# A change to a kernel

A Trainium2 kernel in raw Bass for eight cores. Each change is traced through the code before it is run; then its result is given, and at the end why.

## The inputs

From the reference program:

~~~python
D_MODEL = 1024
BATCH = 8
SEQ = 2048
DEPTH = 1
CTX_LEN = 256
GRID_W = 64
CHUNK = 64
EPS = 1e-6
RET_HEADS = 4
RET_DK = 256
RET_DV = 512
RET_QK = RET_HEADS * RET_DK
RET_V = RET_HEADS * RET_DV
ROPE_THETA = 10000.0
ROPE_FREQS = RET_DK // 4
SSD_INNER = 2 * D_MODEL
SSD_HEADDIM = 64
SSD_HEADS = SSD_INNER // SSD_HEADDIM
SSD_GROUPS = 8
SSD_HPG = SSD_HEADS // SSD_GROUPS
SSD_STATE = 128
SSD_BC = SSD_GROUPS * SSD_STATE
SSD_CONV_W = 5
SSD_CONV_DIM = SSD_INNER + 2 * SSD_BC
SSD_NORM_GROUP = SSD_INNER // SSD_GROUPS
N_BRANCH = 2
IN_SIZES = (RET_QK, RET_QK, RET_V, RET_V, SSD_INNER, SSD_CONV_DIM, 2 * SSD_HEADS, N_BRANCH * D_MODEL)
IN_OFFSETS = tuple(int(o) for o in np.cumsum(IN_SIZES)[:-1])
IN_DIM = int(sum(IN_SIZES))
def setup_inputs(seed: int = 0) -> dict:
    key = jax.random.key(seed)
    ks = jax.random.split(key, 20)
    nrm = lambda k, shape, scale: jax.random.normal(k, shape, jnp.float32) * scale
    x = nrm(ks[0], (BATCH, SEQ, D_MODEL), 1.0)
    c = nrm(ks[1], (BATCH, D_MODEL), 1.0)
    ctx = nrm(ks[2], (BATCH, CTX_LEN, D_MODEL), 1.0)
    c_ctx = nrm(ks[3], (D_MODEL,), 1.0)
    w_mod = nrm(ks[4], (DEPTH, D_MODEL, 3 * D_MODEL), 0.5 * D_MODEL ** -0.5)
    b_mod = nrm(ks[5], (DEPTH, 3 * D_MODEL), 0.02)
    norm_pre_w = 1.0 + nrm(ks[6], (DEPTH, D_MODEL), 0.02)
    norm_post_w = 1.0 + nrm(ks[7], (DEPTH, D_MODEL), 0.02)
    w_in = nrm(ks[8], (DEPTH, D_MODEL, IN_DIM), D_MODEL ** -0.5)
    gamma0 = 1.0 - 2.0 ** (-5.0 - np.arange(RET_HEADS))
    ret_decay = (jnp.asarray(np.log(gamma0 / (1.0 - gamma0)), jnp.float32)[None, None, :]
                 + nrm(ks[9], (DEPTH, 2, RET_HEADS), 0.1))
    ret_gn_w = 1.0 + nrm(ks[10], (DEPTH, RET_V), 0.02)
    ssd_conv_w = nrm(ks[11], (DEPTH, SSD_CONV_W, SSD_CONV_DIM), SSD_CONV_W ** -0.5)
    ssd_conv_b = nrm(ks[12], (DEPTH, SSD_CONV_DIM), 0.02)
    dt0 = jnp.exp(jax.random.uniform(ks[13], (DEPTH, 2, SSD_HEADS), jnp.float32,
                                     float(np.log(1e-3)), float(np.log(1e-1))))
    ssd_dt_bias = dt0 + jnp.log(-jnp.expm1(-dt0))
    ssd_a_log = jnp.log(jax.random.uniform(ks[14], (DEPTH, 2, SSD_HEADS), jnp.float32, 1.0, 16.0))
    ssd_D = 1.0 + nrm(ks[15], (DEPTH, SSD_HEADS), 0.1)
    ssd_norm_w = 1.0 + nrm(ks[16], (DEPTH, SSD_INNER), 0.02)
    w_ret_o = nrm(ks[17], (DEPTH, RET_V, D_MODEL), RET_V ** -0.5)
    w_ssd_o = nrm(ks[18], (DEPTH, SSD_INNER, D_MODEL), SSD_INNER ** -0.5)
    w_out = nrm(ks[19], (DEPTH, D_MODEL, D_MODEL), D_MODEL ** -0.5)
    return {'x': x, 'c': c, 'ctx': ctx, 'c_ctx': c_ctx, 'w_mod': w_mod, 'b_mod': b_mod,
            'norm_pre_w': norm_pre_w, 'norm_post_w': norm_post_w, 'w_in': w_in,
            'ret_decay': ret_decay, 'ret_gn_w': ret_gn_w, 'ssd_conv_w': ssd_conv_w,
            'ssd_conv_b': ssd_conv_b, 'ssd_dt_bias': ssd_dt_bias, 'ssd_a_log': ssd_a_log,
            'ssd_D': ssd_D, 'ssd_norm_w': ssd_norm_w, 'w_ret_o': w_ret_o, 'w_ssd_o': w_ssd_o,
            'w_out': w_out}
~~~

## The kernel

This version passes the check below. Parts that the changes do not touch are left out, as marked.

~~~python
import numpy as np
import ml_dtypes
from contextlib import ExitStack
import concourse.bass as bass
import concourse.mybir as mybir
from concourse.bass_utils import run_bass_kernel_spmd
F32 = mybir.dt.float32
BF16 = mybir.dt.bfloat16
AF = mybir.ActivationFunctionType
ALU = mybir.AluOpType
EPS = 1e-6
NTOK = 2304
# ... lines 13 to 19 left out
def build_program():
# ... lines 21 to 33 left out
    identb_d = din("identb", [128, 128], BF16)
# ... lines 35 to 40 left out
    negm_d = din("negm", [128, 256], BF16)
    identf_d = din("identf", [128, 128])
    out_d = nc.dram_tensor("out", [NLAT, 1024], F32, kind="ExternalOutput").ap()
    yrT_d = nc.dram_tensor("yrT_scr", [2048, NLAT], BF16, kind="Internal").ap()
# ... lines 45 to 53 left out
    with ExitStack() as st:
        def sb(name, shape, dt, stack=st):
            return stack.enter_context(nc.sbuf_tensor(name, list(shape), dt))
        def sem(name):
            return st.enter_context(nc.semaphore(name))
        ps_all = st.enter_context(nc.psum_tensor("ps_all", [128, 4096], F32))
        def bank(i, n=1):
            return ps_all[:, i * 512:(i + n) * 512]
        hT = sb("hT", [128, 8, NTOK], BF16)
        vecs = sb("vecs_s", [128, NV], F32)
        identb = sb("identb_s", [128, 128], BF16)
# ... lines 65 to 69 left out
        s_phase = sem("s_phase")
        def end_phase(e, k):
            e.drain().then_inc(s_phase, 1)
            e.wait_ge(s_phase, 5 * k)
        rw = st.enter_context(ExitStack())
# ... lines 75 to 78 left out
        with ExitStack() as ph:
# ... lines 80 to 107 left out
            def sync_0(e):
                e.dma_start(out=cct[:].rearrange("p a b -> p (a b)"), in_=cct_d[:, :]).then_inc(s_const, 16)
                for dst, src in ((vecs, vecs_d), (identb, identb_d)):
                    e.dma_start(out=dst[:], in_=src[:, :]).then_inc(s_const, 16)
# ... lines 112 to 123 left out
                end_phase(e, 1)
            def scalar_0(e):
                e.wait_ge(s_const, 80)
                e.activation(out=scc[:], in_=cct[:], func=AF.Silu).then_inc(s_scc, 1)
                e.activation(out=nlg[:], in_=rdec[:], func=AF.Exp, scale=-1.0).then_inc(s_nlg, 1)
# ... lines 129 to 135 left out
                for u in range(4):
                    e.wait_ge(s_row, u + 1)
                    e.activation(out=mrow[:, u * 512:(u + 1) * 512], in_=bank(u)[0:2, :], func=AF.Copy).then_inc(s_rowc, 1)
# ... lines 139 to 143 left out
                e.activation(out=wbfR[0][:], in_=wstR[0][:], func=AF.Copy).then_inc(s_castR, 1)
                end_phase(e, 1)
            def vector_0(e):
# ... lines 147 to 158 left out
                e.tensor_tensor(out=modv[:], in0=ps_mod.rearrange("p (a b) -> p a b", b=2),
                                in1=vecs[:, V_BMOD:V_BMOD + 16].unsqueeze(2).broadcast_to([128, 16, 2]), op=ALU.add).then_inc(s_modv, 1)
                e.wait_ge(s_modv, 1)
                e.scalar_tensor_tensor(out=sc1[:], in0=modv[:, 8:16, :], scalar=1.0,
                                       in1=vecs[:, V_NPW:V_NPW + 8].unsqueeze(2).broadcast_to([128, 8, 2]),
# ... lines 164 to 173 left out
                end_phase(e, 1)
            def tensor_0(e):
# ... lines 176 to 182 left out
                for t in range(18):
# ... lines 184 to 186 left out
                    for kc in range(8):
                        ins = e.transpose(pst0[t % 2][:, kc * 128:(kc + 1) * 128], xb0[t % 2][:, kc * 128:(kc + 1) * 128], identb[:])
# ... lines 189 to 195 left out
                end_phase(e, 1)
            def gpsimd_0(e):
                end_phase(e, 1)
# ... lines 199 to 204 left out
        with ExitStack() as ph:
# ... lines 206 to 208 left out
            KT = sb("KT", [128, 2, NTOK], BF16, ph)
            QT = sb("QT", [128, 2, NLAT], BF16, ph)
# ... lines 211 to 215 left out
            S32 = [sb("S32R%d" % d, [128, 1024], F32, ph) for d in range(2)]
# ... lines 217 to 232 left out
            cosb = [ropec[:, 0:32].unsqueeze(2).broadcast_to([128, 32, 64]), ropec[:, 32:96].unsqueeze(1).broadcast_to([128, 32, 64])]
            sinb = [ropec[:, 96:128].unsqueeze(2).broadcast_to([128, 32, 64]), ropec[:, 128:192].unsqueeze(1).broadcast_to([128, 32, 64])]
# ... lines 235 to 254 left out
            s_scp = sem("s_scp")
# ... lines 256 to 309 left out
            def sync_R(e):
# ... lines 311 to 320 left out
                for h in range(4):
# ... lines 322 to 326 left out
                    for c in range(8):
# ... lines 328 to 331 left out
                        dst = yrT_d[h * 512:(h + 1) * 512, 256 * c:256 * c + 256].rearrange("(fc p) t -> p fc t", p=128)
                        e.dma_start(out=dst, in_=yT[n % 2][:]).then_inc(s_yst[n % 2], 16)
                for i in range(2):
                    e.wait_ge(s_yst[i], 16 * 16)
                end_phase(e, 2)
            def scalar_R(e):
                def tables(h):
# ... lines 339 to 343 left out
                    for d in range(2):
                        e.activation(out=t_row[d], in_=rtab[:, 512 + 256 * d:768 + 256 * d], func=AF.Exp, scale=lg[:, 4 * d + h:4 * d + h + 1])
                        e.activation(out=tab[:, 1024 + 2 * d:1026 + 2 * d], in_=rtab[:, 1024 + 2 * d:1026 + 2 * d], func=AF.Exp,
                                     scale=lg[:, 4 * d + h:4 * d + h + 1])
                        e.activation(out=t_g[d], in_=rtab[:, 1028:1029], func=AF.Exp, scale=lg[:, 4 * d + h:4 * d + h + 1])
                    e.wait_ge(s_tmx, h + 1)
                    e.activation(out=tab[:, 0:512], in_=tab[:, 0:512], func=AF.Exp, scale=-1.0).then_inc(s_tab, 1)
                def cast(h, u):
# ... lines 352 to 355 left out
                    e.activation(out=wbf[n % 3][:], in_=wst[n % 2][:], func=AF.Copy).then_inc(s_cast, 1)
                def state_copy(h, d, j):
                    n = 16 * h + 8 * d + j
                    e.wait_ge(s_up, n + 1)
                    if d == 0:
                        dst = Sb[:, 7 - j, :]
                    else:
                        dst = Sf[j % 2][:]
                        if 8 * h + j >= 2:
                            e.wait_ge(s_y, 2 * (8 * h + j - 1))
                    e.activation(out=dst, in_=S32[d][:], func=AF.Copy).then_inc(s_scp, 1)
                def key_evac(h, j):
# ... lines 368 to 370 left out
                    for p in range(2):
                        ins = e.activation(out=Ktm[0][:, t0 + p:t0 + n:2, :], in_=pst[:, 0:n * 256].rearrange("p (t i) -> p t i", i=256)[:, p:n:2, :],
                                           func=AF.Copy, scale=t_kd[0][p])
                    ins.then_inc(s_kf, 1)
                def evac(h, u):
# ... lines 376 to 385 left out
                    if u[0] == "s1" and u[3] < 0:
                        e.activation(out=KT[:, u[2], 0:256], in_=bank(bk)[:, 0:256], func=AF.Copy).then_inc(s_pa, 1)
                    elif u[0] == "s1":
# ... lines 389 to 391 left out
                        e.activation(out=xsb[n % 3][:], in_=bank(bk), func=AF.Copy, scale=1.0 if u[1] == "k" else 1.0 / 16.0).then_inc(s_pa, 1)
                    elif u[0] == "v":
                        e.activation(out=Vt[:, u[2], u[1] * 256:(u[1] + 1) * 256], in_=bank(bk)[:, 0:256], func=AF.Copy).then_inc(s_pa, 1)
# ... lines 395 to 408 left out
                def transposed(n):
# ... lines 410 to 412 left out
                    e.activation(out=yT[n % 2][:].rearrange("p f (q i) -> p q f i", q=2),
                                 in_=pst[:, 0:1024].rearrange("p (q f i) -> p q f i", q=2, f=4), func=AF.Copy).then_inc(s_yc, 1)
# ... lines 415 to 418 left out
                for h in range(4):
# ... lines 420 to 423 left out
                    for m in MIX:
                        if m == "g":
                            evac(h, next(gs))
                        elif m[0] == "t":
                            key_evac(h, int(m[1]))
                        else:
                            state_copy(h, 0, int(m[1]))
                    state_copy(h, 1, 0)
                    for c in range(10):
                        if c < 7:
                            state_copy(h, 1, c + 1)
# ... lines 435 to 444 left out
                end_phase(e, 2)
            def vector_R(e):
                def update(h, d, j):
                    n = 16 * h + 8 * d + j
                    e.wait_ge(s_ds, n + 1)
                    if d == 1 and j == 0:
                        e.wait_ge(s_scp, max(16 * h, 1))
                    else:
                        if n >= 1:
                            e.wait_ge(s_scp, n)
                        if j >= 1:
                            e.wait_ge(s_up, n)
                    if j == 0:
                        e.tensor_copy(out=S32[d][:], in_=psd).then_inc(s_up, 1)
                    else:
                        e.scalar_tensor_tensor(out=S32[d][:], in0=S32[d][:], scalar=t_g[d], in1=psd, op0=ALU.mult, op1=ALU.add).then_inc(s_up, 1)
# ... lines 461 to 467 left out
                def chunk(h, c):
# ... lines 469 to 473 left out
                    e.tensor_tensor(out=Qf[n % 2][:], in0=QT[:, :, 256 * c:256 * c + 256], in1=t_row[0].unsqueeze(1).broadcast_to([128, 2, 256]),
# ... lines 475 to 494 left out
                for h in range(4):
# ... lines 496 to 515 left out
                    for m in MIX:
                        if m[0] == "t":
                            key_evac(h, int(m[1]))
                        elif m[0] == "s":
# ... lines 520 to 533 left out
                end_phase(e, 2)
            def tensor_R(e):
                def project(h, u):
# ... lines 537 to 543 left out
                    elif h >= 1 and bk in (4, 5):
                        e.wait_ge(s_up, 16 * h)
                    elif h >= 1 and bk == 6:
                        e.wait_ge(s_mask, 8 * h)
                    elif h >= 1:
# ... lines 549 to 566 left out
                def key_tr(h, j):
# ... lines 568 to 575 left out
                    for t in range(cnt):
                        for dc in range(2):
                            ins = e.transpose(pst[:, t * 256 + dc * 128:t * 256 + (dc + 1) * 128], KT[:, dc, (t0 + t) * 128:(t0 + t + 1) * 128], identb[:])
# ... lines 579 to 590 left out
                def scores(h, c):
                    n = 8 * h + c
                    if n >= 1:
                        e.wait_ge(s_mask, n)
                    for k in range(2):
                        for dc in range(2):
                            t0 = 256 + 256 * c + 128 * k
                            ins = e.matmul(bank(6)[:, 256 * k:256 * k + 256], lhsT=KT[:, dc, t0:t0 + 128], rhs=QT[:, dc, 256 * c:256 * c + 256],
                                           start=(dc == 0), stop=(dc == 1))
                    ins.then_inc(s_sc, 1)
                for h in range(4):
# ... lines 602 to 605 left out
                    for m in MIX:
                        if m == "g":
                            project(h, next(gs))
                        elif m[0] == "t":
# ... lines 610 to 617 left out
                    scores(h, 0)
                    state(h, 1, 1)
                    for c in range(10):
                        if c < 6:
                            state(h, 1, c + 2)
                        if c < 7:
                            scores(h, c + 1)
# ... lines 625 to 627 left out
                        if c < 8:
                            n = 8 * h + c
                            e.wait_ge(s_scp, 16 * h + 8 + c + 1)
# ... lines 631 to 644 left out
                        if c >= 2:
# ... lines 646 to 649 left out
                            for qt in range(2):
                                for fc in range(4):
                                    ins = e.transpose(pst[:, qt * 512 + fc * 128:qt * 512 + (fc + 1) * 128], yg[2 * (n % 2) + qt][:, fc * 128:(fc + 1) * 128], identb[:])
                            ins.then_inc(s_trR, 1)
                end_phase(e, 2)
            def gpsimd_R(e):
                def carry(h, c):
                    n = 8 * h + c
                    if n >= 2:
                        e.wait_ge(s_y, 2 * (n - 1))
                    e.tensor_tensor(out=Qb[n % 2][:], in0=QT[:, :, 256 * c:256 * c + 256], in1=t_row[1].unsqueeze(1).broadcast_to([128, 2, 256]),
                                    op=ALU.mult).then_inc(s_qb, 1)
                for h in range(4):
# ... lines 663 to 665 left out
                    for x in ROT:
# ... lines 667 to 669 left out
                        dst = KT[:, dc, 256 + qb * 512:256 + (qb + 1) * 512] if kind == "k" else QT[:, dc, qb * 512:(qb + 1) * 512]
                        e.tensor_tensor(out=dst, in0=rt[2 * (n % 2)][:], in1=rt[2 * (n % 2) + 1][:], op=ALU.add).then_inc(s_rope, 1)
                    e.wait_ge(s_rope, 16 * (h + 1))
                    e.wait_ge(s_tab, h + 1)
                    carry(h, 0)
                    for c in range(9):
                        if c < 7:
                            carry(h, c + 1)
# ... lines 678 to 684 left out
                end_phase(e, 2)
# ... lines 686 to 691 left out
        tabs = st.enter_context(ExitStack())
# ... lines 693 to 698 left out
        with ExitStack() as ph:
# ... lines 700 to 720 left out
            s_gt = sem("sD_gt")
# ... lines 722 to 744 left out
            s_wtc = sem("sD_wtc")
# ... lines 746 to 750 left out
            def sync_D(e):
# ... lines 752 to 771 left out
                e.wait_ge(s_gt, 2)
# ... lines 773 to 776 left out
                end_phase(e, 3)
            def scalar_D(e):
                e.activation(out=aexp[:], in_=vecs[0:64, V_AL:V_AL + 1], func=AF.Exp).then_inc(s_aexp, 1)
                e.wait_ge(s_wdt, 16)
                e.activation(out=wdt[:], in_=wdtf[:], func=AF.Copy).then_inc(s_wdtc, 1)
                for b in range(5):
                    t0, n = (0, 256) if b == 0 else (256 + (b - 1) * 512, 512)
                    e.wait_ge(s_dtp, b + 1)
                    e.activation(out=dt[:, t0:t0 + n], in_=bank(b)[0:64, 0:n], func=AF.Exp, bias=vecs[0:64, V_DTB:V_DTB + 1]).then_inc(s_dte, 1)
# ... lines 786 to 791 left out
                e.activation(out=ets[0:32, 1:16], in_=tot[0:32, 1:16], func=AF.Exp).then_inc(s_ets, 1)
                for s in range(1, 16):
                    ins = e.activation(out=ets[32:64, s:s + 1], in_=tot[32:64, 17 - s:18 - s], func=AF.Exp)
                ins.then_inc(s_ets, 1)
                e.wait_ge(s_wstS, 16)
                e.activation(out=wbfS[0][:], in_=wstS[:], func=AF.Copy).then_inc(s_castS, 1)
                e.wait_ge(s_cum, 2)
                e.activation(out=hi[0][0][:], in_=cum[:], func=AF.Copy).then_inc(s_hi, 1)
                e.activation(out=ec[:], in_=cum[:, NCTX:], func=AF.Exp).then_inc(s_ec, 1)
                e.wait_ge(s_wsum, 2)
                e.activation(out=wt[:], in_=wt[:], func=AF.Exp).then_inc(s_we, 1)
                e.activation(out=hi[1][0][:], in_=nl[:], func=AF.Copy).then_inc(s_hi, 1)
                for i in range(2):
                    e.wait_ge(s_r1, i + 1)
                    e.activation(out=hi[i][1][:], in_=rest[i][:], func=AF.Copy).then_inc(s_mid, 1)
                e.wait_ge(s_wstS, 32)
                e.activation(out=wbfS[1][:], in_=wstS[:], func=AF.Copy).then_inc(s_castS, 1)
                for j in range(3):
                    e.wait_ge(s_wtr, j + 1)
                    e.activation(out=wall[:, 6 * j:6 * j + 6, :], in_=bank(5 + j)[:, 0:384].rearrange("p (t q) -> p t q", q=64),
                                 func=AF.Copy).then_inc(s_wtc, 1)
                end_phase(e, 3)
            def vector_D(e):
# ... lines 815 to 826 left out
                e.tensor_tensor(out=cum[32:64, 0:NCTX], in0=tot[32:64, 0:1].broadcast_to([32, NCTX]), in1=cum[32:64, 0:NCTX], op=ALU.subtract)
                e.tensor_tensor(out=lat(cum)[32:64], in0=tot[32:64, 1:17].unsqueeze(2).broadcast_to([32, 16, 128]), in1=lat(cum)[32:64],
# ... lines 829 to 835 left out
                e.tensor_tensor(out=wt[:, 0:NCTX], in0=tot[:, 0:1].broadcast_to([64, NCTX]), in1=nl[:, 0:NCTX], op=ALU.add).then_inc(s_wsum, 1)
                e.tensor_tensor(out=lat(wt), in0=tot[:, 1:17].unsqueeze(2).broadcast_to([64, 16, 128]), in1=lat(nl), op=ALU.add).then_inc(s_wsum, 1)
# ... lines 838 to 845 left out
                e.tensor_tensor(out=grow[:, 2048:3072], in0=ps_all[0:1, 1024:2048], in1=grow[:, 1024:2048], op=ALU.add).then_inc(s_gt, 1)
                e.wait_ge(s_gt, 1)
                e.tensor_tensor(out=grow[:, 2048:3072], in0=grow[:, 2048:3072], in1=grow[:, 0:1024], op=ALU.mult).then_inc(s_gt, 1)
                end_phase(e, 3)
            def tensor_D(e):
# ... lines 851 to 861 left out
                ins.then_inc(s_gmod, 1)
                e.wait_ge(s_we, 1)
                e.wait_ge(s_cD, 32)
                for j in range(3):
                    for t in range(6):
# ... lines 867 to 873 stand in the diff
            scalar_D(nc.scalar)
            vector_D(nc.vector)
            tensor_D(nc.tensor)
            gpsimd_D(nc.gpsimd)
        s_yd = [sem("sS_yd%d" % k) for k in range(2)]
        with ExitStack() as ph:
# ... lines 880 to 883 left out
            BT = sb("BT", [128, 2308], BF16, ph)
            CT = sb("CT", [128, 2308], BF16, ph)
# ... lines 886 to 889 left out
            S_st = sb("S_st", [128, 32, 256], BF16, ph)
            S32 = [sb("S32_%d" % i, [128, 512], F32, ph) for i in range(2)]
            Eb = [sb("Eb%d" % i, [128, 8, 128], BF16, ph) for i in range(3)]
            Cs = [sb("Cs%d" % i, [128, 8, 128], BF16, ph) for i in range(2)]
            Dec = [sb("Dec%d" % i, [128, 1024], F32, ph) for i in range(2)]
            Ms = [sb("Ms%d" % i, [128, 8, 128], BF16, ph) for i in range(2)]
            segt = [sb("segt%d" % i, [64, 2560], BF16, ph) for i in range(2)]
            negm = sb("negm_s", [128, 2, 128], BF16, ph)
            onesb = sb("onesb", [128, 128], BF16, ph)
            tt = [sb("tt%d" % k, [128, 512], F32, ph) for k in range(2)]
            sq = [sb("sq%d" % k, [128, 512], BF16, ph) for k in range(2)]
# ... lines 901 to 906 stand in the diff
            s_wst, s_cast = s_wstS, s_castS
            s_mset = sem("sS_mset")
            s_pp = sem("sS_pp")
            s_pev = sem("sS_pev")
            s_tap = sem("sS_tap")
            s_xs = sem("sS_xs")
# ... lines 913 to 917 left out
            s_add = sem("sS_add")
            s_scp = sem("sS_scpS")
# ... lines 920 to 922 left out
            s_dec = sem("sS_dec")
            s_scr = sem("sS_scr")
            s_m = sem("sS_m")
# ... lines 926 to 936 left out
            def a_list(g):
                return [(g, "z", j) for j in range(8)] + ([(g + 1, 0, b) for b in range(5)] if g < 7 else [])
            def l_list(g):
                return [(g + 1, k, b) for k in (1, 2, 3) for b in range(len(tile_blocks(k)))] if g < 7 else []
            PP = PRE + [x for g in range(8) for x in a_list(g) + l_list(g)]
            N_PP = order(PP)
# ... lines 943 to 947 left out
            for g in range(8):
# ... lines 949 to 951 left out
                for c in range(16):
                    if g < 7 and c in (6, 7, 8):
                        B5 += [("t", g + 1, 0, c - 6)]
                    if g < 7 and c in (11, 12, 13):
                        B5 += [("t", g + 1, 1, c - 11)]
                    if c % 4 == 2 and c >= 6:
# ... lines 958 to 963 stand in the diff
            def unit_col(u):
                g, k = u
                if k in ("z0", "z1"):
                    return 6144 + g * 256 + int(k[1]) * 128
                return 8192 + (g * 256, g * 256 + 128, 2048 + g * 128, 3072 + g * 128)[k]
            U_END = {u: max(N_PP[x] for x in PP if unit_of(x) == u) for u in UNITS}
            def chan(g, k):
                return (g * 2, g * 2 + 1, 16 + g, 24 + g)[k]
            def last_blk(g, k):
                return N_PP[g, k, len(tile_blocks(k)) - 1]
            def step_tiles(u):
                return (u, u) if u < 2 else (u, 19 - u)
            def sync_S(e):
# ... lines 977 to 1005 left out
                e.dma_start(out=negm[:].rearrange("p d i -> p (d i)"), in_=negm_d[:, :]).then_inc(s_cS, 16)
# ... lines 1007 to 1012 left out
                for g in range(8):
# ... lines 1014 to 1024 left out
                    for c in range(16):
                        if c % 4 == 0 and c >= 4:
                            if c < 12:
                                segload(g, c // 4 + 1)
                            elif g < 7:
# ... lines 1030 to 1032 left out
                        elif g < 7:
# ... lines 1034 to 1050 left out
                end_phase(e, 4)
            def scalar_S(e):
                def cast(u):
# ... lines 1054 to 1057 left out
                    e.activation(out=wbf[n % 3][:], in_=wst[:], func=AF.Copy).then_inc(s_cast, 1)
                def raw_evac(x):
                    g, k, b = x
                    n = N_PP[x]
# ... lines 1062 to 1067 left out
                    e.activation(out=raw[k % 2][:, r0:r0 + w], in_=bank(6 + (n - 1) % 2)[:, 0:w], func=AF.Copy).then_inc(s_pev, 1)
                def z_evac(g, j):
                    n = N_PP[g, "z", j]
                    if j == 0 and g >= 1:
                        e.wait_ge(s_gz, 8 * g)
                    e.wait_ge(s_pp, n)
                    e.activation(out=szT[:, j // 4, (j % 4) * 512:(j % 4) * 512 + 512], in_=bank(6 + (n - 1) % 2), func=AF.Silu).then_inc(s_pev, 1)
                def conv_silu(g, k):
                    e.wait_ge(s_tap, 5 * (4 * g + k + 1))
                    bias = vecs[:, V_CONVB + chan(g, k):V_CONVB + chan(g, k) + 1]
                    if g >= 1:
                        e.wait_ge(s_stt, 8 * (g - 1))
                        if k == 2:
                            e.wait_ge(s_scr, 4 * g)
                    if k == 3:
                        if g >= 1:
                            e.wait_ge(s_cs, 16 * g)
                            e.wait_ge(s_scr, 4 * g)
                        e.activation(out=CT[:, 260:], in_=acc[:, 260:], func=AF.Silu, bias=bias).then_inc(s_xs, 1)
                    else:
                        dst = BT if k == 2 else xsT[g % 2][k]
                        e.activation(out=dst[:], in_=acc[:], func=AF.Silu, bias=bias).then_inc(s_xs, 1)
                def tr_evac(g, k, i):
                    e.wait_ge(s_b5w, N_B5["t", g, k, i])
                    if g >= 1:
                        e.wait_ge(s_y, 16 * (g - 1))
                        e.wait_ge(s_xw, 17 * g)
                        e.wait_ge(s_st, 16 * g)
                    dst = B_tm[:, 6 * i:6 * i + 6, :] if k == 2 else xs_tm[g % 2][:, 6 * i:6 * i + 6, k * 128:(k + 1) * 128]
                    e.activation(out=dst, in_=b5b[:, 0:768].rearrange("p (a b) -> p a b", b=128), func=AF.Copy).then_inc(s_b5r, 1)
# ... lines 1098 to 1101 left out
                def rstd(g, b):
                    n = N_B5["s", g, b]
                    e.wait_ge(s_b5w, n)
                    if 4 * g + b >= 1:
                        e.wait_ge(s_yo, 8 * g + 2 * b)
                    e.activation(out=rst[:], in_=bank(5), func=AF.Ln, scale=1.0 / 256.0, bias=epsc[:, 0:1]).then_inc(s_b5r, 1)
                    e.wait_ge(s_b5r, n)
                    e.activation(out=rst[:], in_=rst[:], func=AF.Exp, scale=-0.5).then_inc(s_rst, 1)
                def state_copy(g, s):
# ... lines 1111 to 1123 stand in the diff
                for b in range(5):
                    raw_evac((0, 1, b))
                conv_silu(0, 0)
                cast((0, 3))
                for i in range(3):
                    tr_evac(0, 0, i)
# ... lines 1130 to 1133 left out
                for i in range(3):
                    tr_evac(0, 1, i)
                for b in range(4):
                    raw_evac((0, 3, b))
                conv_silu(0, 2)
                cast((0, "z1"))
# ... lines 1140 to 1154 stand in the diff
                        z_evac(g, s + 1)
                        if g < 7 and s == 4:
                            cast((g + 1, 0))
                    if g >= 1:
                        rstd(g - 1, 3)
                    for s in range(7, 16):
                        state_copy(g, s)
                        if g < 7 and s < 12:
# ... lines 1163 to 1170 stand in the diff
                        if c + 2 < 16:
                            decay(g, c + 2)
                        if g < 7:
                            if c < 14:
                                raw_evac(l_list(g)[c])
# ... lines 1176 to 1189 left out
                end_phase(e, 4)
            def vector_S(e):
                def tap(g, k, kk):
                    n = 5 * (4 * g + k) + kk
                    lo = 260 if k == 3 else 0
                    src = raw[k % 2][:, lo + kk:2308 + kk]
                    wk = vecs[:, V_CONVW + kk * 32 + chan(g, k):V_CONVW + kk * 32 + chan(g, k) + 1]
                    if kk == 0:
                        e.wait_ge(s_pev, last_blk(g, k))
                        if n >= 5:
                            e.wait_ge(s_xs, 4 * g + k)
                        e.tensor_scalar(out=acc[:, lo:], in0=src, scalar1=wk, scalar2=None, op0=ALU.mult).then_inc(s_tap, 1)
                    else:
                        e.wait_ge(s_tap, n)
# ... lines 1204 to 1219 stand in the diff
                    e.tensor_tensor(out=dst, in0=dst, in1=ds, op=ALU.add).then_inc(s_add, 1)
                def mask(g, c):
                    n = 16 * g + c
                    e.wait_ge(s_dec, n + 1)
                    e.wait_ge(s_scr, 4 * g + c // 4 + 1)
                    if n >= 2:
                        e.wait_ge(s_y, n - 1)
                    sc = bank(4)[:, (c % 4) * 128:(c % 4) * 128 + 128]
                    e.tensor_tensor(out=Ms[c % 2][:], in0=sc.unsqueeze(1).broadcast_to([128, 8, 128]),
                                    in1=Dec[c % 2][:].rearrange("p (a i) -> p a i", i=128), op=ALU.mult).then_inc(s_m, 1)
                def carry(g, c):
                    n = 16 * g + c
                    e.wait_ge(s_e[n % 3], 32 * (n // 3 + 1))
                    e.wait_ge(s_xs, 4 * g + 4)
                    if n >= 2:
                        e.wait_ge(s_y, n - 1)
                    e.tensor_tensor(out=Cs[c % 2][:], in0=CT[:, 260 + c * 128:388 + c * 128].unsqueeze(1).broadcast_to([128, 8, 128]),
                                    in1=Eb[n % 3][:], op=ALU.mult).then_inc(s_cs, 1)
# ... lines 1238 to 1250 left out
                for k in range(3):
                    for kk in range(5):
                        tap(0, k, kk)
                for g in range(8):
                    if g >= 1:
                        skip_term(g - 1, 3)
                    for kk in range(3):
                        tap(g, 3, kk)
                    chain(g, 0)
                    tap(g, 3, 3)
                    chain(g, 1)
                    tap(g, 3, 4)
                    for s in range(2, 16):
                        chain(g, s)
                        if s == 11 and g >= 1:
                            normed(g - 1, 3)
# ... lines 1267 to 1279 stand in the diff
                            normed(g, c // 4 - 1)
                skip_term(7, 3)
                normed(7, 3)
                end_phase(e, 4)
            def tensor_S(e):
                def proj(x):
                    g, k, j = x
                    n = N_PP[x]
                    u = unit_of(x)
                    w = wbf[(N_U[u] - 1) % 3]
# ... lines 1290 to 1295 stand in the diff
                    ins.then_inc(s_pp, 1)
                def tr(g, k, i):
                    n = N_B5["t", g, k, i]
                    e.wait_ge(s_xs, 4 * g + k + 1)
                    if n >= 2:
                        e.wait_ge(s_b5r, n - 1)
                    src = BT if k == 2 else xsT[g % 2][k]
                    for j in range(6):
                        t = 6 * i + j
                        u0 = t * 128 if t < 2 else 260 + (t - 2) * 128
                        ins = e.transpose(b5b[:, j * 128:(j + 1) * 128], src[:, u0:u0 + 128], identb[:])
# ... lines 1307 to 1313 left out
                def state(g, s):
# ... lines 1315 to 1317 left out
                    if s == 0:
                        e.wait_ge(s_b5r, N_B5["t", g, 2, 2])
                        if g >= 1:
                            e.wait_ge(s_stt, 8 * g)
                            e.wait_ge(s_dec, 16 * g)
                    if s >= 4:
                        e.wait_ge(s_add, n - 3)
                    for d in range(2):
                        for u in units:
                            ins = e.matmul(bank(s % 4)[:, d * 256:(d + 1) * 256], lhsT=B_tm[:, step_tiles(u)[d], :], rhs=xw[:, (17 * g + u) % 4, d, :],
                                           start=(u == units[0]), stop=(u == units[-1]))
                    ins.then_inc(s_st, 1)
                def seg(g, c):
# ... lines 1331 to 1347 stand in the diff
                    e.wait_ge(s_xs, 4 * g + 4)
                    if 4 * g + b >= 1:
                        e.wait_ge(s_m, 16 * g + 4 * b)
                    for j in range(4):
                        u0 = 260 + (4 * b + j) * 128
                        ins = e.matmul(bank(4)[:, j * 128:(j + 1) * 128], lhsT=BT[:, u0:u0 + 128], rhs=CT[:, u0:u0 + 128], start=True, stop=True)
                    ins.then_inc(s_scr, 1)
                def out(g, c):
                    n = 16 * g + c
                    e.wait_ge(s_m, n + 1)
# ... lines 1358 to 1363 stand in the diff
                    for h in range(4):
                        o = bank(h // 2)[64 * (h % 2):64 * (h % 2) + 64, i0:i0 + 128]
                        for d in range(2):
                            e.matmul(o, lhsT=xs_tm[g % 2][:, 2 + c, h * 64:(h + 1) * 64], rhs=Ms[c % 2][:, 4 * d + h, :], start=(d == 0), stop=False)
                        for d in range(2):
                            ins = e.matmul(o, lhsT=S_st[:, 16 * d + c, h * 64:(h + 1) * 64], rhs=Cs[c % 2][:, 4 * d + h, :], start=False, stop=(d == 1))
                    ins.then_inc(s_y, 1)
                for x in PRE[0:10]:
                    proj(x)
                for i in range(3):
                    tr(0, 0, i)
                for x in PRE[10:15]:
                    proj(x)
                for i in range(3):
                    tr(0, 1, i)
                for x in PRE[15:19]:
                    proj(x)
                e.wait_ge(s_cS, 64)
                for g in range(8):
# ... lines 1383 to 1386 left out
                    proj((g, "z", 0))
                    proj((g, "z", 1))
                    for s in range(4, 16):
                        state(g, s)
                        if s < 10:
                            proj((g, "z", s - 2))
                        elif g < 7 and s < 15:
# ... lines 1394 to 1417 stand in the diff
                e.memset(epsc[:], EPS)
                for i in range(2):
                    for (p0, p1) in ((0, 2), (258, 262), (2310, 2312)):
                        ins = e.memset(raw[i][:, p0:p1], 0.0)
                ins.then_inc(s_mset, 1)
                def gate(g, b):
                    for k in range(2):
                        e.wait_ge(s_stt, 8 * g + 2 * b + k + 1)
                        e.wait_ge(s_pev, N_PP[g, "z", 7])
                        e.tensor_tensor(out=tt[k][:], in0=tt[k][:], in1=szT[:, k, b * 512:(b + 1) * 512], op=ALU.mult).then_inc(s_gz, 1)
                def scaled(g, u):
# ... lines 1429 to 1434 left out
                    for d in range(2):
                        t = step_tiles(u)[d]
                        ins = e.tensor_tensor(out=xw[:, n % 4, d, :].rearrange("p (h q) -> p h q", h=4), in0=xs_tm[g % 2][:, t, :].rearrange("p (h q) -> p h q", h=4),
                                              in1=wall[:, t, 32 * d + 4 * g:32 * d + 4 * g + 4].unsqueeze(2).broadcast_to([128, 4, 64]), op=ALU.mult)
# ... lines 1439 to 1452 left out
                end_phase(e, 4)
# ... lines 1454 to 1459 left out
        with ExitStack() as ph:
# ... lines 1461 to 1489 left out
            s_add = sem("s_add")
# ... lines 1491 to 1500 left out
            def sync_F(e):
                def load(br, fo):
                    for p in PIECES:
# ... lines 1504 to 1515 left out
                        elif what == "o":
# ... lines 1517 to 1545 left out
                for t in range(16):
                    if t >= 2:
                        e.wait_ge(s_add, t - 1)
                    e.dma_start(out=xF[t % 2], in_=x_d[t * 128:(t + 1) * 128, :]).then_inc(s_xF[t % 2], 16)
                    if t >= 1:
                        e.wait_ge(s_add, t)
                        e.dma_start(out=out_d[(t - 1) * 128:t * 128, :], in_=oF[(t - 1) % 2][:]).then_inc(s_out[(t - 1) % 2], 16)
                e.wait_ge(s_add, 16)
# ... lines 1554 to 1556 left out
                end_phase(e, 5)
            def scalar_F(e):
                def cast(br, fo):
                    for p in PIECES:
# ... lines 1561 to 1565 left out
                        if p[2] == "g":
                            if m >= 3:
                                e.wait_ge(s_pG, 4 * (m - 2))
                            e.activation(out=wG[m % 3][:], in_=wst[n % 3][:], func=AF.Copy).then_inc(s_wG, 1)
                        else:
                            e.activation(out=wO[:, :, fo * 128:(fo + 1) * 128], in_=wst[n % 3][:], func=AF.Copy).then_inc(s_wG, 1)
# ... lines 1572 to 1593 left out
                end_phase(e, 5)
            def vector_F(e):
                for (br, fo, tb) in IDX:
# ... lines 1597 to 1599 left out
                    if br == 0:
                        dst = mT[:, fo, tb * 512:(tb + 1) * 512]
                    else:
                        dst = tm[n % 2][:]
                        if n >= 35:
                            e.wait_ge(s_mT, n - 34)
                    e.tensor_tensor(out=dst, in0=bank(n % 2), in1=sg[n % 2][:], op=ALU.mult).then_inc(s_mm, 1)
# ... lines 1607 to 1617 left out
                end_phase(e, 5)
            def tensor_F(e):
# ... lines 1620 to 1658 left out
                end_phase(e, 5)
            def gpsimd_F(e):
# ... lines 1661 to 1674 left out
                for fo in range(8):
                    for tb in range(4):
                        n = N_IDX[1, fo, tb]
                        e.wait_ge(s_mm, n)
                        dst = mT[:, fo, tb * 512:(tb + 1) * 512]
                        e.tensor_tensor(out=dst, in0=dst, in1=tm[n % 2][:], op=ALU.add).then_inc(s_mT, 1)
                        if tb == 1 and fo + 2 < 8:
                            cast(1, fo + 2)
                for t in range(16):
                    e.wait_ge(s_oF, t + 1)
                    e.wait_ge(s_xF[t % 2], 16 * (t // 2 + 1))
                    e.tensor_tensor(out=oF[t % 2][:], in0=oF[t % 2][:], in1=xF[t % 2], op=ALU.add).then_inc(s_add, 1)
                end_phase(e, 5)
# ... lines 1688 to 1693 left out
def host_constants():
    bf = ml_dtypes.bfloat16
    identb = np.eye(128, dtype=np.float32).astype(bf)
# ... lines 1697 to 1716 left out
    NEG = -30000.0
    negm = np.stack([np.where(i >= k, 0.0, NEG), np.where(i < k, 0.0, NEG)], axis=1)
    negm = negm.reshape(128, 256).astype(np.float32).astype(bf)
# ... lines 1720 to 1727 left out
    return dict(identb=identb, swapb=swapb, ropec=ropec, rtab=rtab, negm=negm, segc=segc.reshape(64, 2560).astype(bf),
# ... lines 1729 to 1756 left out
        m.update(x=np.ascontiguousarray(inputs["x"][b], f), ctx=np.ascontiguousarray(inputs["ctx"][b], f), cct=cct)
# ... lines 1758 to 1764 left out
~~~

## The check

Each version is built for the chip and then run in the instruction-level simulator with its race detector on. The run must end, and the outputs must be finite and agree with the reference within bounds. A version can fail by a data race, a semaphore race, a deadlock, NaN or inf, wrong values, a read of memory that it has not written, or a refusal by the build. The simulator fills memory that was never written with NaN and refuses most reads of bytes that still belong to an earlier tile.

## Change 1, to the kernel above

~~~diff
--- before.py
+++ after.py
@@ -867,7 +867,9 @@
                         tk = (6 * j + t) * 128
                         ins = e.matmul(bank(5 + j)[:, t * 64:(t + 1) * 64], lhsT=wt[:, tk:tk + 128], rhs=identf[:], start=True, stop=True)
                     ins.then_inc(s_wtr, 1)
-                end_phase(e, 3)
+                e.drain().then_inc(s_phase, 1)
+                e.wait_ge(s_wtc, 3)
+                e.wait_ge(s_gt, 2)
             def gpsimd_D(e):
                 end_phase(e, 3)
             sync_D(nc.sync)
@@ -901,6 +903,8 @@
             rst = sb("rst", [128, 512], F32, ph)
             yo = [sb("yo%d" % k, [128, 512], BF16, ph) for k in range(2)]
             epsc = sb("epsc", [128, 1], F32, ph)
+            ring = [S32[0], S32[1], Dec[1]]
+            SLOT = [s % 3 for s in range(12)] + [0, 1, 0, 1]
             etv = etp[:].rearrange("p (d g h s) -> p d g h s", d=2, g=8, h=4)
             b5b = bank(5).bitcast(BF16)
             s_cS = sem("sS_cS")
@@ -958,6 +962,7 @@
                         B5 += [("s", g, c // 4 - 1)]
             B5 += [("s", 7, 3)]
             N_B5 = order(B5)
+            SEGB = (6, 0, 2)
             def unit_of(x):
                 g, k, b = x
                 return (g, "z%d" % (b // 4)) if k == "z" else (g, k)
@@ -1111,13 +1116,13 @@
                     e.wait_ge(s_add, 16 * g + s + 1)
                     if g >= 1:
                         e.wait_ge(s_y, 16 * g)
-                    e.activation(out=S_st[:, s:32 - s:31 - 2 * s, :], in_=S32[s % 2][:].rearrange("p (d q) -> p d q", d=2), func=AF.Copy).then_inc(s_scp, 1)
+                    e.activation(out=S_st[:, s:32 - s:31 - 2 * s, :], in_=ring[SLOT[s]][:, 0:512].rearrange("p (d q) -> p d q", d=2), func=AF.Copy).then_inc(s_scp, 1)
                 def decay(g, c):
                     n = 16 * g + c
                     e.wait_ge(s_seg, n + 1)
                     if n >= 2:
                         e.wait_ge(s_m, n - 1)
-                    e.activation(out=Dec[c % 2][:], in_=bank(2, 2), func=AF.Exp).then_inc(s_dec, 1)
+                    e.activation(out=Dec[c % 2][:], in_=bank(SEGB[min(c, 2)], 2), func=AF.Exp).then_inc(s_dec, 1)
                 for b in range(5):
                     raw_evac((0, 0, b))
                 cast((0, 2))
@@ -1140,15 +1145,15 @@
                 for g in range(8):
                     for i in range(3):
                         tr_evac(g, 2, i)
+                    state_copy(g, 0)
                     z_evac(g, 0)
+                    state_copy(g, 1)
                     z_evac(g, 1)
                     if g >= 1:
                         square(g - 1, 3)
-                    state_copy(g, 0)
                     z_evac(g, 2)
-                    state_copy(g, 1)
+                    state_copy(g, 2)
                     z_evac(g, 3)
-                    state_copy(g, 2)
                     conv_silu(g, 3)
                     for s in range(3, 7):
                         state_copy(g, s)
@@ -1163,8 +1168,8 @@
                             raw_evac((g + 1, 0, s - 7))
                         if g < 7 and s == 13:
                             cast((g + 1, 1))
-                    decay(g, 0)
-                    decay(g, 1)
+                        if s in (13, 14):
+                            decay(g, s - 13)
                     for c in range(16):
                         if g < 7 and c in (5, 10, 15):
                             conv_silu(g + 1, c // 5 - 1)
@@ -1204,16 +1209,19 @@
                         e.scalar_tensor_tensor(out=acc[:, lo:], in0=src, scalar=wk, in1=acc[:, lo:], op0=ALU.mult, op1=ALU.add).then_inc(s_tap, 1)
                 def chain(g, s):
                     n = 16 * g + s
-                    dst = S32[s % 2][:]
+                    dst = ring[SLOT[s]][:, 0:512]
                     ds = bank(s % 4)
-                    if n >= 2:
-                        e.wait_ge(s_scp, n - 1)
+                    if s in (0, 1):
+                        if g >= 1:
+                            e.wait_ge(s_scp, n - 1)
+                    elif s >= 3:
+                        e.wait_ge(s_scp, n - 1 if s >= 14 else n - 2)
                     if s == 0:
                         e.wait_ge(s_st, n + 1)
                         e.tensor_copy(out=dst, in_=ds).then_inc(s_add, 1)
                         return
                     e.wait_ge(s_add, n)
-                    e.tensor_tensor(out=dst.rearrange("p (d h q) -> p d h q", d=2, h=4), in0=S32[1 - s % 2][:].rearrange("p (d h q) -> p d h q", d=2, h=4),
+                    e.tensor_tensor(out=dst.rearrange("p (d h q) -> p d h q", d=2, h=4), in0=ring[SLOT[s - 1]][:, 0:512].rearrange("p (d h q) -> p d h q", d=2, h=4),
                                     in1=etv[:, :, g, :, s].unsqueeze(3).broadcast_to([128, 2, 4, 64]), op=ALU.mult).then_inc(s_mul, 1)
                     e.wait_ge(s_mul, 15 * g + s)
                     e.wait_ge(s_st, n + 1)
@@ -1267,13 +1275,16 @@
                     carry(g, 0)
                     mask(g, 0)
                     for c in range(16):
+                        if g < 7 and c < 15 and c % 5:
+                            tap(g + 1, c // 5, c % 5)
                         if c % 4 == 0 and c >= 4:
                             skip_term(g, c // 4 - 1)
-                        if g < 7 and c < 15 and c % 5:
-                            tap(g + 1, c // 5, c % 5)
-                        if c < 15:
+                        if c < 15 and c % 4 < 3:
                             mask(g, c + 1)
                             carry(g, c + 1)
+                        if c < 15 and c % 4 == 3:
+                            carry(g, c + 1)
+                            mask(g, c + 1)
                         if g < 7 and c < 15 and c % 5 == 0:
                             tap(g + 1, c // 5, 0)
                         if c % 4 == 3 and c >= 7:
@@ -1290,6 +1301,8 @@
                     e.wait_ge(s_cast, N_U[u])
                     if n >= 3:
                         e.wait_ge(s_pev, n - 2)
+                    if g >= 1 and x in l_list(g - 1)[0:2]:
+                        e.wait_ge(s_dec, 16 * (g - 1) + 1)
                     t0, cnt = (256 + (j % 4) * 512, 512) if k == "z" else tile_blocks(k)[j][0:2]
                     for kc in range(8):
                         ins = e.matmul(bank(6 + (n - 1) % 2)[:, 0:cnt], lhsT=w[:, kc, :], rhs=hT[:, kc, t0:t0 + cnt], start=(kc == 0), stop=(kc == 7))
@@ -1331,17 +1344,23 @@
                     n = 16 * g + c
                     b = 4 * g + c // 4
                     i0 = (c % 4) * 128
-                    if n >= 1:
+                    if c == 0:
+                        if n >= 1:
+                            e.wait_ge(s_dec, n)
+                        e.wait_ge(s_pev, N_PP[a_list(g)[-1]])
+                    elif c == 1:
+                        e.wait_ge(s_add, n + 13)
+                    elif c == 2:
+                        e.wait_ge(s_add, 16 * (g + 1))
+                    else:
                         e.wait_ge(s_dec, n)
-                    if c == 0:
-                        e.wait_ge(s_add, 16 * (g + 1))
                     if c % 4 == 0:
                         e.wait_ge(s_sg[b % 2], 128 * (b // 2 + 1))
                     st = segt[b % 2]
                     for d in range(2):
-                        e.matmul(bank(2 + d).rearrange("p (h i) -> p h i", h=4), lhsT=identb[:], rhs=negm[:, d:d + 1, :].broadcast_to([128, 4, 128]),
-                                 start=True, stop=False)
-                        ins = e.matmul(bank(2 + d).rearrange("p (h i) -> p h i", h=4), lhsT=st[32 * d:32 * d + 32, i0:i0 + 128],
+                        o = bank(SEGB[min(c, 2)] + d).rearrange("p (h i) -> p h i", h=4)
+                        e.matmul(o, lhsT=identb[:], rhs=negm[:, d:d + 1, :].broadcast_to([128, 4, 128]), start=True, stop=False)
+                        ins = e.matmul(o, lhsT=st[32 * d:32 * d + 32, i0:i0 + 128],
                                        rhs=st[32 * d:32 * d + 32, 512:2560].rearrange("p (h t) -> p h t", h=4)[:, :, i0:i0 + 128], start=False, stop=True)
                     ins.then_inc(s_seg, 1)
                 def scores(g, b):
@@ -1358,6 +1377,7 @@
                     e.wait_ge(s_cs, n + 1)
                     if c == 0:
                         e.wait_ge(s_scp, 16 * (g + 1))
+                        e.wait_ge(s_dec, n + 2)
                     elif c % 4 == 0:
                         e.wait_ge(s_stt, 8 * g + 2 * (c // 4))
                     i0 = (c % 4) * 128
@@ -1394,24 +1414,25 @@
                             proj((g + 1, 0, s - 10))
                         if s == 9 and g >= 1:
                             sumsq(g - 1, 3)
-                    scores(g, 0)
+                        if s == 12:
+                            scores(g, 0)
                     seg(g, 0)
                     seg(g, 1)
                     for c in range(16):
-                        if c % 4 == 3 and c < 15:
-                            scores(g, c // 4 + 1)
                         if c + 2 < 16:
                             seg(g, c + 2)
+                        if g < 7 and c < 14:
+                            proj(l_list(g)[c])
+                        out(g, c)
+                        if c % 4 == 2 and c < 14:
+                            scores(g, c // 4 + 1)
                         if g < 7:
-                            if c < 14:
-                                proj(l_list(g)[c])
                             if c in (6, 7, 8):
                                 tr(g + 1, 0, c - 6)
                             if c in (11, 12, 13):
                                 tr(g + 1, 1, c - 11)
                         if c % 4 == 2 and c >= 6:
                             sumsq(g, c // 4 - 1)
-                        out(g, c)
                 sumsq(7, 3)
                 end_phase(e, 4)
             def gpsimd_S(e):
~~~

### Trace

1. Hunks in order.
 - `tensor_D`: PE keeps its `s_phase` increment, but waits on `s_wtc` 3 and `s_gt` 2 instead of 15.
 - `ring`, `SLOT`: Dec[1] becomes a third chain slot. `SEGB = (6, 0, 2)`: seg/decay use banks 6-7 for c=0, 0-1 for c=1, 2-3 after.
 - `state_copy` reads the ring, `decay` reads SEGB banks.
 - ACT order: copies 0, 1, 2 each earlier; decays 0 and 1 go into s=13 and s=14.
 - `chain`: new slots and `s_scp` waits.
 - DVE c loop: tap before skip_term; carry before mask when c%4==3.
 - `proj`: extra `s_dec` wait. `seg`: new waits and banks. `out`: extra `s_dec` at c=0.
 - PE order: scores(g,0) at s=12, later scores at c=2, 6, 10, with out before scores, tr and sumsq.

2. Phase exit of PE. Can it touch something still in use in phase D? Without 15 it reaches `proj(PRE[0])` and `PRE[1]`: n=1 writes bank 6, n=2 bank 7. n=3 waits `s_pev` 1, which only scalar_S increments. ACT read banks 5-7 for `wall`, and `s_wtc` 3 follows the last of those reads. DVE's read of `ps_all[0:1, 1024:2048]` precedes `s_gt` 2. Operands are hT and `wbf[0]`; the cast is gated by `s_cast`. The list behind `wbf` is left out, but `s_cast = s_castS` ties it to phase D's casts. PE writes no SBUF, so no reused SBUF allocation is overwritten by it.

3. `s_phase` counting. PE adds one in D and its next in `end_phase(e, 4)`. Could that second one satisfy another engine's wait for 15? Before it, PE needs ACT's evacuations, DVE's masks, sync's `s_cS` 64 and the printed gpsimd `scaled` products through state. All four have then left phase 3. The count stays unambiguous.

4. Ring slots. s=0..11 use 0,1,2 cyclically; 12,13,14,15 use 0,1,0,1.
 - s=3 overwrites copy 0's source: `n - 2` = 16g+1, copies through 0 done.
 - s=12 and 13 overwrite 9 and 10: 16g+10 and 16g+11, exact.
 - s=14 overwrites 12: `n - 1` = 16g+13, exact. s=15 overwrites 13: 16g+14, exact.
 - Next group: s=0 overwrites old 14, n-1 = 16g-1, exact. s=1 overwrites old 15, n-1 = 16g, exact.
 Inputs: s=12 reads slot 2 and writes 0; 13 reads 0, writes 1; 14 reads 1, writes 0; 15 reads 0, writes 1. None aliases its input. The multiply, then add, are separated by `s_mul`, and the next chain by `s_add`.

5. s=2 has no `s_scp` wait and writes Dec[1]. Is the previous user finished? Copy (g-1,11) is covered by chain(g,0)'s wait of 16g-1. Decay (g-1,15) preceded mask (g-1,15) by `s_dec`. Mask (g-1,15) was awaited through `s_m` by PE's out(g-1,15), which PE issues ahead of state(g,0); state also waits `s_dec` 16g. Chain(g,0) waits for state(g,0). A completed path therefore separates the mask's read from chain 2's write, beyond DVE queue order. In g=0 nobody used Dec[1] before, and chain 2 writes all 512 columns that copy 2 and chain 3 read.

6. decay(g,1) writes Dec[1] while it was a ring slot. The last readers are chain 12's multiply and copy 11. seg(g,1) has n=16g+1 and waits `s_add` n+13 = 16g+14, so chain 13 is complete and chain 12's read is over. Copy 11 is earlier on ACT; further, state_copy(14) waits `s_add` 16g+15, and chain 14 waited `s_scp` 16g+13, copies through 12. That closes the write.

7. Banks of seg.
 - c=0, banks 6-7: the waited `s_pev` is N_PP of the last member of `a_list(g)`, so all five (g+1,0,*) blocks (or z7 at g=7) are evacuated. The next writers, `l_list(g)[0:2]`, wait `s_dec` 16g+1, that is decay(g,0). Index 2 onward follows on PE and waits on `s_pev`.
 - c=1, banks 0-1: states 12 and 13 used them; chains 12, 13 are done at 16g+14. out(g,0) overwrites 0-1 and waits `s_dec` n+2 = 16g+2, decay 1 done.
 - c=2, banks 2-3: states 14 and 15; `s_add` 16(g+1) covers both.
 - c=3: `s_dec` 16g+3 covers decay 2; c=15 covers decay 14 likewise.
 States of g+1 wait `s_dec` 16(g+1) and `s_stt` 8(g+1), freeing banks 0-3. The Trainium skill's PSUM page makes overlapping engine accesses in one bank and quadrant an error, and these waits separate each pair.

8. Dec[0]: decay(g,0) waits `s_m` 16g-1, mask (g-1,14) done. Mask(g,0) waits `s_dec` 16g+1.

9. Does the early decay block? ACT at s=13: copy 13 needs chain 13, then decay 0 needs seg 0. PE reaches seg 0 after state 15, which waits `s_add` 16g+12. Chains through 13 need only copies through 10, already issued. Chain 14 needs copy 12 and chain 15 needs copy 13, both before decay 0. Decay 1 needs seg 1, hence chain 13 only. Copy 15 then follows. No cycle. The raw evacuations at s=7..11 and the z evacuations also precede decay 0 on ACT.

10. Early copies on ACT. Copy 0 now precedes z_evac 0, and copy 1 precedes z_evac 1. States 0..3 must lie in the left-out lines before proj z0, since the visible loop begins at 4. Chain 0 needs taps of (g,3), whose raw data and conv_silu(g,2) came earlier, and skip_term(g-1,3). Square(g-1,3) is later now, but sumsq(g-1,3) awaits it only at PE s=9, and normed at DVE s=11. The gpsimd order is left out; nothing printed makes states 0-2 wait on ACT's z_evac.

11. scores. At s=12 it needs `s_xs` 4g+4 from conv_silu(g,3), issued on ACT after copy 2, and mask (g-1,15). At c=2, scores(g,1) waits `s_m` 16g+4, mask 3: DVE iteration 2, using decay 3 from ACT iteration 1 and seg 3 from PE iteration 1. At c=6 mask 7 needs decay 7 (ACT iteration 5) and tap (g+1,1,1); its conv_silu (g+1,0) needs taps finished at c=4. At c=10 mask 11 precedes that iteration's tap. mask(g,4) waits scores(g,1), already issued at PE c=2. None waits in a circle.

12. Bank 5 order. In B5 transposes precede sumsq at each c; PE still issues tr and then sumsq. Moving them after out(g,c) only adds mask and carry (g,c), both issued by DVE in iteration c-1. Conv_silu at c=15 for k=2 waits `s_scr` 4(g+1), reached at c=10, so BT is not overwritten early. Carry before mask at c=3 uses separate counters `s_cs` and `s_m`, and out waits for both.

13. Weighing. No access was left unordered and no cycle appeared. The riskiest access is decay(g,1)'s write of Dec[1] over ring slot 2, closed by `e.wait_ge(s_add, n + 13)` with copy 14's own wait. Residual doubt lies in left-out gpsimd, sync and ACT lines. The forecast is a pass.

Verdict before the run: it passes the check (chance of passing: 86 in 100).

### Result

The version passed the check.

## Why change 1 passed

A near version failed with a data race:

~~~text
PsumBankConflict: PSUM bank conflict (core 0): DVE READ(ps_all) and the earlier PE WRITE(ps_all) both use PSUM bank 4, partitions 0-31, and nothing orders them: the earlier instruction is PE instruction #4636 and engine DVE is only synchronized with PE instructions through #4634.
Prior Instruction I-15187 :  PE Matmult out=[dt.float32@ps_all_set+2176:[[4096, 128], [1, 128]]] in=[dt.bfloat16@CT_set+900:[[2308, 128], [1, 128]], dt.bfloat16@BT_set+900:[[2308, 128], [1, 128]]] start_tensor_calc=True stop_tensor_calc=True tile_size=(128, 128) tile_position=(0, 0)  update:S[sS_scr]++1
[cut]
~~~

From that version to this one:

~~~diff
--- before.py
+++ after.py
@@ -1084,9 +1084,9 @@
                         e.wait_ge(s_stt, 8 * (g - 1))
                         if k == 2:
-                            e.wait_ge(s_scr, 8 * g)
+                            e.wait_ge(s_scr, 4 * g)
                     if k == 3:
                         if g >= 1:
                             e.wait_ge(s_cs, 16 * g)
-                            e.wait_ge(s_scr, 8 * g)
+                            e.wait_ge(s_scr, 4 * g)
                         e.activation(out=CT[:, 260:], in_=acc[:, 260:], func=AF.Silu, bias=bias).then_inc(s_xs, 1)
                     else:
@@ -1230,5 +1230,5 @@
                     n = 16 * g + c
                     e.wait_ge(s_dec, n + 1)
-                    e.wait_ge(s_scr, 8 * g + c // 2 + 1)
+                    e.wait_ge(s_scr, 4 * g + c // 4 + 1)
                     if n >= 2:
                         e.wait_ge(s_y, n - 1)
@@ -1280,7 +1280,10 @@
                         if c % 4 == 0 and c >= 4:
                             skip_term(g, c // 4 - 1)
-                        if c < 15:
+                        if c < 15 and c % 4 < 3:
                             mask(g, c + 1)
                             carry(g, c + 1)
+                        if c < 15 and c % 4 == 3:
+                            carry(g, c + 1)
+                            mask(g, c + 1)
                         if g < 7 and c < 15 and c % 5 == 0:
                             tap(g + 1, c // 5, 0)
@@ -1361,13 +1364,11 @@
                                        rhs=st[32 * d:32 * d + 32, 512:2560].rearrange("p (h t) -> p h t", h=4)[:, :, i0:i0 + 128], start=False, stop=True)
                     ins.then_inc(s_seg, 1)
-                def scores(g, p):
-                    n = 8 * g + p
-                    if p == 0:
-                        e.wait_ge(s_xs, 4 * g + 4)
-                    if n >= 2:
-                        e.wait_ge(s_m, 2 * (n - 1))
-                    for c in (2 * p, 2 * p + 1):
-                        u0 = 260 + c * 128
-                        ins = e.matmul(bank(4)[:, (c % 4) * 128:(c % 4) * 128 + 128], lhsT=BT[:, u0:u0 + 128], rhs=CT[:, u0:u0 + 128], start=True, stop=True)
+                def scores(g, b):
+                    e.wait_ge(s_xs, 4 * g + 4)
+                    if 4 * g + b >= 1:
+                        e.wait_ge(s_m, 16 * g + 4 * b)
+                    for j in range(4):
+                        u0 = 260 + (4 * b + j) * 128
+                        ins = e.matmul(bank(4)[:, j * 128:(j + 1) * 128], lhsT=BT[:, u0:u0 + 128], rhs=CT[:, u0:u0 + 128], start=True, stop=True)
                     ins.then_inc(s_scr, 1)
                 def out(g, c):
@@ -1414,16 +1415,17 @@
                         if s == 9 and g >= 1:
                             sumsq(g - 1, 3)
-                        if s in (11, 13):
-                            scores(g, (s - 11) // 2)
+                        if s == 12:
+                            scores(g, 0)
                     seg(g, 0)
                     seg(g, 1)
                     for c in range(16):
-                        if c % 2 == 1 and c < 12:
-                            scores(g, (c + 3) // 2)
                         if c + 2 < 16:
                             seg(g, c + 2)
+                        if g < 7 and c < 14:
+                            proj(l_list(g)[c])
+                        out(g, c)
+                        if c % 4 == 2 and c < 14:
+                            scores(g, c // 4 + 1)
                         if g < 7:
-                            if c < 14:
-                                proj(l_list(g)[c])
                             if c in (6, 7, 8):
                                 tr(g + 1, 0, c - 6)
@@ -1432,5 +1434,4 @@
                         if c % 4 == 2 and c >= 6:
                             sumsq(g, c // 4 - 1)
-                        out(g, c)
                 sumsq(7, 3)
                 end_phase(e, 4)
~~~

The place where the near version broke is PSUM bank 4, which PE fills in `scores` while DVE's `mask` reads it. The rule, from the message and the PSUM skill page, is that two engines' accesses to one bank and quadrant must be ordered even at disjoint columns.

Here `scores(g, b)` fills all four column blocks after `e.wait_ge(s_m, 16 * g + 4 * b)`, so every mask of the earlier block has finished. Each mask waits `s_scr` at `4 * g + c // 4 + 1`. The new call sites, s == 12 and c = 2, 6, 10, keep those waits reachable: mask 3, 7 or 11 is issued by DVE in that same iteration.

The near version filled half a bank and waited only `2 * (n - 1)`. Its PE write at `CT_set+900` is 260 + 5 * 128, so c = 5 and p = 2; `ps_all_set+2176` is bank 4, column 128. With g's base added, that call waits for masks 0 and 1 only.

The reader is likely mask(g, 2): it waits `s_y` 16g+1, out(g, 0), which PE issued just before this scores pair. That fits "only synchronized with PE instructions through #4634". Its columns differ from those written, but the bank is the same.

The trace in hindsight. The forecast was right. The bank work of step 7 and the wait-cycle work of steps 9 and 11 carry it, but bank 4 is not examined as a shared bank; step 11 uses `s_m` 16g+4 only to show that nothing blocks. So the risk the near run exposes was closed by a wait the trace quoted for another purpose.

Step 12 is false in "only adds mask and carry (g,c)". At c = 6, `scores(g, 2)` now precedes `tr` and `sumsq`, adding mask 7; at c = 10, mask 11 precedes `sumsq`. At c = 8 and 12, `out` also waits `s_stt` 8g+4 and 8g+6 ahead of `tr`.

Step 10 placed states 0 to 3 in left-out lines, and step 3 leaned on state's left-out waits. The pass settles the doubt about those lines for the simulator; no chip run is shown.

To carry over. When writes into a PSUM bank are moved earlier or split by columns, check that the writer waits for every other engine's pending read of that bank, not just reads of the columns being refilled.
